# A change to a kernel

A Trainium2 kernel in Tile. Each change is traced through the code before it is run; then its result is given, and at the end why.

## The inputs

From the reference program:

~~~python
D_MODEL = 1024
BATCH = 1
SEQ = 1024
DEPTH = 2
DEC_BATCH = 1
DEC_SEQ = 256
PAST_LEN = 128
HEAD_DIM = 64
A_HEADS = 4
A_VDIM = 2 * HEAD_DIM
B_HEADS = 4
C_HEADS = 4
MEM_TOKENS = 256
GRID_W = 64
NA_ROWS = 8
NA_COLS = 16
T5_BUCKETS = 32
T5_MAX_DIST = 128
Q_BLOCK = 128
D_FF = 2816
CONV_WIDTH = 3
EPS = 1e-6
A_QK = A_HEADS * HEAD_DIM
A_V = A_HEADS * A_VDIM
B_W = B_HEADS * HEAD_DIM
C_W = C_HEADS * HEAD_DIM
MIX_WIDTH = A_V + B_W + C_W
IN_SPLITS = (A_QK, A_QK, A_QK, A_QK, A_V, B_W, B_W, B_W, C_W)
IN_WIDTH = 4 * A_QK + A_V + 3 * B_W + C_W
kernel_name = 'hymba_diff_natten_mem_encoder'
_drawn_inputs = setup_inputs
def setup_inputs(seed: int = 0) -> dict:
    key = jax.random.key(seed)
    ks = jax.random.split(key, 32)
    nrm = jax.random.normal
    f32 = jnp.float32
    def gain(k, shape):
        return 1.0 + 0.02 * nrm(k, shape, f32)
    return {
        'x_prompt': nrm(ks[0], (BATCH, SEQ, D_MODEL), f32),
        'x_sample': nrm(ks[1], (DEC_BATCH, DEC_SEQ, D_MODEL), f32),
        'mem_prompt': nrm(ks[2], (BATCH, MEM_TOKENS, D_MODEL), f32),
        'mem_sample': nrm(ks[3], (DEC_BATCH, MEM_TOKENS, D_MODEL), f32),
        'norm1_g': gain(ks[4], (DEPTH, D_MODEL)),
        'w_in': nrm(ks[5], (DEPTH, D_MODEL, IN_WIDTH), f32) * D_MODEL ** -0.5,
        'qn_a': gain(ks[6], (DEPTH, HEAD_DIM)),
        'kn_a': gain(ks[7], (DEPTH, HEAD_DIM)),
        'lam_q1': 0.1 * nrm(ks[8], (DEPTH, HEAD_DIM), f32),
        'lam_k1': 0.1 * nrm(ks[9], (DEPTH, HEAD_DIM), f32),
        'lam_q2': 0.1 * nrm(ks[10], (DEPTH, HEAD_DIM), f32),
        'lam_k2': 0.1 * nrm(ks[11], (DEPTH, HEAD_DIM), f32),
        'subln_g': gain(ks[12], (DEPTH, A_VDIM)),
        'rel_bias': 0.5 * nrm(ks[13], (T5_BUCKETS, A_HEADS), f32),
        'qn_b': gain(ks[14], (DEPTH, HEAD_DIM)),
        'kn_b': gain(ks[15], (DEPTH, HEAD_DIM)),
        'na_bias': 0.5 * nrm(ks[16], (DEPTH, B_HEADS, 2 * NA_ROWS - 1, 2 * NA_COLS - 1), f32),
        'mem_g': gain(ks[17], (DEPTH, D_MODEL)),
        'w_mem_kv': nrm(ks[18], (DEPTH, D_MODEL, 2 * C_W), f32) * D_MODEL ** -0.5,
        'qn_c': gain(ks[19], (DEPTH, HEAD_DIM)),
        'kn_c': gain(ks[20], (DEPTH, HEAD_DIM)),
        'w_out': nrm(ks[21], (DEPTH, MIX_WIDTH, D_MODEL), f32) * MIX_WIDTH ** -0.5,
        'norm2_g': gain(ks[22], (DEPTH, D_MODEL)),
        'w_up': nrm(ks[23], (DEPTH, D_MODEL, 2 * D_FF), f32) * D_MODEL ** -0.5,
        'conv_w': nrm(ks[24], (DEPTH, CONV_WIDTH, 2 * D_FF), f32) * CONV_WIDTH ** -0.5,
        'conv_b': 0.01 * nrm(ks[25], (DEPTH, 2 * D_FF), f32),
        'w_down': nrm(ks[26], (DEPTH, D_FF, D_MODEL), f32) * D_FF ** -0.5,
    }
def setup_inputs(seed=0):
    import zlib
    import numpy as np
    out = dict(_drawn_inputs(seed))
    spreads = {}
    factors = {'qn_a': 4.185,
     'kn_a': 4.14,
     'lam_q1': 2.99,
     'subln_g': 3.866,
     'qn_b': 8.0,
     'kn_b': 8.0,
     'mem_g': 8.0,
     'qn_c': 8.0,
     'kn_c': 8.0,
     'norm2_g': 3.002,
     'conv_b': 5.872}
    for name, (base, spread) in spreads.items():
        noise = np.random.default_rng([zlib.crc32(name.encode()), seed]).standard_normal(out[name].shape)
        drawn = base * np.exp(spread * noise) if base else spread * noise
        out[name] = __import__('jax').numpy.asarray(drawn.astype(out[name].dtype))
    for name, factor in factors.items():
        out[name] = (out[name] * factor).astype(out[name].dtype)
    return out
~~~

## The kernel

This version passes the check below. Parts that the changes do not touch are left out, as marked.

~~~python
import itertools
import math
from contextlib import ExitStack
import numpy as np
import concourse.bass as bass
import concourse.tile as tile
from concourse import mybir
from concourse._compat import with_exitstack
F32 = mybir.dt.float32
F32R = mybir.dt.float32r
I32 = mybir.dt.int32
AF = mybir.ActivationFunctionType
# ... lines 13 to 18 left out
KD = 8
NFF = 22
# ... lines 21 to 26 left out
G_FF = 28
G_MEM = G_FF + 3 * NFF
NG = G_MEM + 4
V_N1, V_N2, V_NM, V_QK, V_SUB, V_CONV = 0, 16, 32, 48, 60, 62
# ... lines 31 to 33 left out
CH = ((256, 4, 0, 0), (512, 2, 0, 2), (512, 2, 512, 6))
# ... lines 35 to 56 left out
):
# ... lines 58 to 63 left out
    pool = ctx.enter_context(tc.tile_pool(name="slots", bufs=NSLOT))
# ... lines 65 to 67 left out
    pp1 = ctx.enter_context(tc.tile_pool(name="pp1", bufs=4, space=PSUM))
    dram = ctx.enter_context(tc.tile_pool(name="scratch", bufs=1, space=DRAM))
    def slot(shape=(1024,), dt=F32, n="s"):
# ... lines 71 to 78 left out
        return pp1.tile([128, *shape], F32, tag="p1", name=nm(n))
# ... lines 80 to 121 left out
    for l in range(L):
# ... lines 123 to 127 left out
        order += [(l, G_FF), (l, G_FF + 1)]
        for j in range(1, NFF + 1):
            up = [(l, G_FF + 3 * j + i) for i in range(2)] if j < NFF else []
            if j == NFF - 1:
                up.reverse()
            order += up[:1] + [(l, G_FF + 3 * j - 1)] + up[1:]
# ... lines 134 to 141 left out
    def w_split(eng=pol):
        i = ws["sp"]
        if ws["ld"] <= i:
            w_load()
        r = raws.pop(i)
        h, lo = slot(dt=F32R, n="wh"), slot(dt=F32R, n="wl")
        copy(h, r)
        eng.tensor_tensor(out=lo, in0=r, in1=f32(h), op=OP.subtract)
        hls[i] = (h, lo)
        ws["sp"] += 1
    def w_ahead(n_split, n_load):
        while ws["sp"] < min(ws["gt"] + n_split, len(order)):
            w_split()
        while ws["ld"] < min(ws["sp"] + n_load, len(order)):
            w_load()
    def w_get(l, g, n_split=1, n_load=2):
        i = ws["gt"]
        assert order[i] == (l, g), (order[i], l, g)
        while ws["sp"] <= i:
            w_split()
        ws["gt"] += 1
        w_ahead(n_split, n_load)
        return hls.pop(i)
# ... lines 165 to 176 left out
    def norm_sq(acc, t, i):
        s = slot(t.shape[1:], n="sq")
        act(out=flat(s), in_=flat(t), func=AF.Square)
        def half(x):
            a = x.shape[1] // 2
            dve.tensor_tensor(out=x[:, 0:a], in0=x[:, 0:a], in1=x[:, a:2 * a], op=OP.add)
            return x[:, 0:a]
        def add():
            x = s
            if t.shape[1] == 4 or i == 3:
                x = half(s)
            if not acc:
                acc.append(x)
            else:
                (pol if now else dve).tensor_tensor(out=acc[0], in0=acc[0], in1=x, op=OP.add)
                if t.shape[1] == 4 or i == 2:
                    acc[0] = half(acc[0])
        now = i == 1 and t.shape[1] == 2
        if now:
            add()
        return (lambda: None) if now else add
    def norm_a(xt):
        acc = []
        for i, t in enumerate(xt):
            norm_sq(acc, t, i)()
        return acc
    def norm_root(acc, T, r=None):
        nt = T // 128
        ps = P1(n="pn")
        x = acc[0][:, 0]
# ... lines 207 to 219 left out
    def norm_parts(xt, st, T, g0, hs, ls, every=4):
        rs = []
        def tile(i):
            def f():
                t = xt[i]
# ... lines 225 to 233 left out
                hs.append(h)
                ls.append(lo)
            return f
        return [lambda: rs.append(norm_spread(st(), T))] + [tile(i) for i in range(len(xt))]
    def norm_stat(acc, T, rs):
        nt = T // 128
        st = norm_root(acc, T, rs)
# ... lines 241 to 248 left out
    def gain_tile(t, i, g0, hs, ls, beside=False):
        a = t.shape[1]
        h, lo = slot(t.shape[1:], F32R, n="hh"), slot(t.shape[1:], F32R, n="hl")
        g = [vcol(g0 + a * i + j) for j in range(a)]
        if beside:
            y = slot(t.shape[1:], n="xg")
            for j in range(a):
                act(out=y[:, j], in_=t[:, j], func=AF.Copy, scale=g[j])
            copy(flat(h), flat(y))
            pol.tensor_tensor(out=flat(lo), in0=flat(y), in1=f32(flat(h)), op=OP.subtract)
        else:
            for j in range(a):
                act(out=h[:, j], in_=t[:, j], func=AF.Copy, scale=g[j])
            for j in range(a):
                dve.scalar_tensor_tensor(out=lo[:, j], in0=t[:, j], scalar=g[j], in1=f32(h[:, j]),
                                         op0=OP.mult, op1=OP.subtract)
        hs.append(h)
        ls.append(lo)
    def gain_split(xt, g0):
        hs, ls = [], []
        for i, t in enumerate(xt):
            gain_tile(t, i, g0, hs, ls)
# ... lines 271 to 325 left out
    def lambdas():
# ... lines 327 to 331 left out
        dve.tensor_reduce(out=e[:, 0:4], in_=pr.rearrange("p a b c -> p (a b) c"), op=OP.add, axis=AX.X)
# ... lines 333 to 377 left out
    def mem_norm(l):
# ... lines 379 to 383 left out
        def sq():
            d["acc"] = norm_a(d["mt"])
        def stat():
            d["spread"] = norm_stat(d["acc"], 512, rsx[:, l, 10:14])
# ... lines 388 to 390 left out
    def mem_products(l, due):
# ... lines 392 to 394 left out
        for i in range(2):
            wh, wl = w_view(w_get(l, G_MEM + i, 2, 2), 8)
# ... lines 397 to 400 left out
            sq.append(qk_square(ps, 512))
        g = [w_view(w_get(l, G_MEM + 2 + i, 2, 2), 4) for i in range(2)]
# ... lines 403 to 434 left out
    def load_x(src, c):
        T, a, _, i0 = CH[c]
        ts = []
        for i in range(KD // a):
            t = slot((a, T), n="x")
            dma(out=flat(t), in_=src[i0 + i])
            ts.append(t)
# ... lines 442 to 445 left out
    def v_units(l, u, g, H, c):
# ... lines 447 to 450 left out
        def unit(tp):
            ps = []
            def f():
                ps.append(P1((2, 256), n="pv"))
                for t in range(2):
                    for k in range(KD):
                        wh, wl = g[k // 4]
                        t1 = 128 * (2 * tp + t)
                        ah, al = fk(H[0], c, k)[:, t1:t1 + 128], fk(H[1], c, k)[:, t1:t1 + 128]
# ... lines 460 to 462 left out
            def e():
                if not vt:
                    vt.append(slot((4, 256), n="vt"))
# ... lines 466 to 473 left out
    def v_get(l, u):
        return [w_view(w_get(l, 2 * u + i, 0 if u != 1 else 1, 1), 4) for i in range(2)]
    def v_begin(l, H):
        g = v_get(l, 2)
        units = v_units(l, 2, g, H, 0)
        units[0][0]()
        early[l] = (g, units)
    def projections(l, H, er, hook):
# ... lines 482 to 484 left out
        def due(at, f):
            later.append((at, next(count), f))
# ... lines 487 to 497 left out
        for c in range(3):
            for i, u in enumerate(us):
                if len(g) == i:
                    g.append(v_get(l, u))
                hook("v", 2 * c + i)
                units = v_units(l, u, g[i], H, c) if c or i or not begun else begun[1]
# ... lines 504 to 517 left out
        for i, (name, p, kind) in enumerate(COLS):
# ... lines 519 to 523 left out
            wh, wl = w_view(w_get(l, G_COL + i, 2 if i == 13 else 1, 2), 8)
            z = slot(n="z")
            grp["z"].append(z)
            for c in (1, 0, 2):
                T, _, t0, _ = CH[c]
                ps = P1(n="pc")
                for k in range(KD):
                    mm3(ps[:, :T], wh[:, k], wl[:, k], fk(H[0], c, k), fk(H[1], c, k), k == 0, k == KD - 1)
# ... lines 532 to 571 left out
        for c in range(3):
            hook("v", 8 + c)
            for k, (f, e) in enumerate(v_units(l, 1, g, H, c)):
# ... lines 575 to 592 left out
    def pipe(steps, filler):
        ticks = {}
        for t, st in enumerate(steps):
            for place, lag, f in st:
                ticks.setdefault(t + lag, []).append((place, t, f))
# ... lines 598 to 609 left out
    def softmax4(st, src, p):
        dve.tensor_reduce(out=st[:, 0:4], in_=src, op=OP.min, axis=AX.X)
        for i in range(4):
            expo(p[:, i], src[:, i], st[:, i:i + 1], st[:, 4 + i:5 + i])
    def panel_step(qk, bias, v_ap, osb):
        d = {}
        def s0():
# ... lines 617 to 628 left out
            dve.tensor_reduce(out=st[:, 0:4], in_=src, op=OP.min, axis=AX.X)
# ... lines 630 to 652 left out
    def c_steps(l, osb, S):
# ... lines 654 to 687 left out
        for p in range(2):
# ... lines 689 to 691 left out
            for qb in range(0, 8, 2):
# ... lines 693 to 695 left out
                st.append(panel_step(qk, None, v_ap(0), lambda p=p, qb=qb: osb[6 + p][0][:, qb:qb + 2, :]))
# ... lines 697 to 699 left out
            st.append(panel_step(qk, None, v_ap(1), lambda p=p: osb[6 + p][1]))
            out.append((prep(p), st))
        return out
    def b_step(i, p, osb, S):
# ... lines 704 to 711 left out
        def s0():
# ... lines 713 to 715 left out
            for hd in range(2):
# ... lines 717 to 728 left out
                d["p"].append(s)
# ... lines 730 to 733 left out
        def s1():
            d["at"] = []
            for hd in range(2):
# ... lines 737 to 746 left out
                d["at"].append(at)
            if nkt == 5:
                for hd in range(2):
                    dve.tensor_copy(d["at"][hd][0:64, 4], p5[0:64, hd])
# ... lines 751 to 762 left out
    def b_steps(l, osb, S):
        def prep(p):
            r = {}
            cp = dve.tensor_copy if p else copy
            def load(hd, i):
                def f():
# ... lines 769 to 778 left out
                    if i == 0:
# ... lines 780 to 784 left out
                        S["bt", p].append((bt, bi))
# ... lines 786 to 788 left out
            def split(hd, i):
                def f():
                    t = r.pop((hd, i))
                    if i == 0:
# ... lines 793 to 795 left out
                        S["bs", p].append(sp)
# ... lines 797 to 803 left out
        for p in range(2):
# ... lines 805 to 812 left out
            out.append((prep(p), st))
        return out
    def a_step(l, h, qb, osb, S):
# ... lines 816 to 818 left out
        def half(c):
            st = d["st"]
            H = S["a", h]
            q, (kh, kl) = H["q"][c], H["k"][c]
# ... lines 823 to 826 left out
            d["p"].append(p)
            m, bl = st[:, c:c + 1], st[:, 2 + c:3 + c]
            ml, mr = st[:, 4 + c:5 + c], st[:, 6 + c:7 + c]
            if hi < 1024:
                dve.tensor_reduce(out=mr, in_=ps[:, hi:], op=OP.min, axis=AX.X)
            if lo:
                dve.tensor_reduce(out=ml, in_=ps[:, :lo], op=OP.min, axis=AX.X)
# ... lines 834 to 872 left out
    def a_sample(l, h, osb, S):
        d = {}
        def s0():
            st = stats()
            H = S["a", h]
            sp, kl, tb = H["sp"], H["skl"], S["tb"][h // 2][:, h % 2]
# ... lines 879 to 916 left out
    def a_prep(l, h, osb, S):
        p, r0 = h // 2, 64 * (h % 2)
        H = S["a", h] = {"q": [None, None], "k": [None, None]}
        r = {}
        cp = copy if h else dve.tensor_copy
        def load_s():
# ... lines 923 to 935 left out
            H["vs"] = vs
        def split_s():
# ... lines 938 to 942 left out
            H.update(sp=sp, skl=kl)
        def load(n):
            def f():
                if n == "q1":
                    H["va"] = slot((8, 128), n="va")
                    dma(out=H["va"], in_=vd[l][p][2:10, :, 128 * (h % 2):128 * (h % 2) + 128].rearrange("t p n -> p t n"))
# ... lines 949 to 951 left out
        def split(n):
            def f():
# ... lines 954 to 956 left out
                H[n[0]][int(n[1]) - 1] = x[0] if n[0] == "q" else x
# ... lines 958 to 995 left out
    def out_pieces(l, stage, MIX, X, src):
# ... lines 997 to 999 left out
        def piece(gi, c, m0, nm_):
            T, a, _, i0 = CH[c]
            def f():
                if gi not in hold:
                    hold[gi] = [x.rearrange("p (m k n) -> p m k n", m=nmc, k=len(ks)) for x in w_get(l, G_OUT + g0 + gi, 1, 1)]
# ... lines 1005 to 1012 left out
                if X[c][m // a] is None:
                    X[c][m // a] = slot((a, T), n="x")
                    dma(out=flat(X[c][m // a]), in_=src[i0 + m // a])
                x = X[c][m // a][:, m % a:m % a + nm_]
# ... lines 1017 to 1024 left out
                if stage < 2 and (m + nm_) % a == 0:
                    xt, i = X[c][m // a], i0 + m // a
                    X[c][m // a] = None
                    stores.append(lambda: dma(out=xd[i], in_=flat(xt)))
# ... lines 1029 to 1031 left out
        for gi in range(n):
            for c in range(3):
                for m0 in range(0, nmc, 2 if c == 0 else 1):
                    pieces.append((gi, c, piece(gi, c, m0, 2 if c == 0 else 1)))
        return pieces
    def ff_up(H, w):
        wh, wl = w_view(w, 8)
        z = {}
        def piece(c, k0, k1):
            def f():
# ... lines 1042 to 1049 left out
                for k in range(k0, k1):
                    mm3(o, wh[:, k], wl[:, k], fk(H[0], c, k), fk(H[1], c, k), k == 0, k == KD - 1)
# ... lines 1052 to 1056 left out
    def ff_conv(l, t, z, a, s):
        w0, w1, w2, b = [vcol(V_CONV + (l * 44 + t) * 4 + i) for i in range(4)]
        out = []
        for acc, c, n in ((a, 1, 1024), (s, 0, 256)):
            def src(c=c):
                return z[0][:, :256] if c == 0 else flat(z[1])
            def f(acc=acc, n=n, src=src):
                act(out=acc, in_=src(), func=AF.Identity, scale=w1, bias=b)
                dve.scalar_tensor_tensor(out=acc[:, 1:n], in0=src()[:, 0:n - 1], scalar=w0, in1=acc[:, 1:n],
                                         op0=OP.mult, op1=OP.add)
            def g(acc=acc, n=n, src=src):
                dve.scalar_tensor_tensor(out=acc[:, 0:n - 1], in0=src()[:, 1:n], scalar=w2, in1=acc[:, 0:n - 1],
# ... lines 1069 to 1071 left out
    def ff_act(av, sv, ag, sg, au, silu=False):
        out = []
        for a, g, n in ((av, ag, 1024), (sv, sg, 256)):
# ... lines 1075 to 1082 left out
            out.append(f)
# ... lines 1084 to 1104 left out
    def ff_down(X, *parts):
        out = []
        for c in range(3):
            T, a, t0, _ = CH[c]
            def step(c, m0, n, T=T, a=a, t0=t0):
                def f():
# ... lines 1111 to 1117 left out
                    x = X[c][m0 // a][:, m0 % a:m0 % a + n]
# ... lines 1119 to 1123 left out
    def layer(l, H, er, hook, tail):
        S = {"tb": [None, None]}
# ... lines 1126 to 1143 left out
        projections(l, H, er, hk)
        mark(nc, f"att{l}")
        MIX = [[[None] * (KD // CH[c][1]) for c in range(3)] for _ in range(2)]
        X = [[None] * (KD // CH[c][1]) for c in range(3)]
# ... lines 1148 to 1150 left out
        for h in range(4):
            steps.append(a_sample(l, h, osb, S))
            steps += [a_step(l, h, qb, osb, S) for qb in range(8)]
        at = {}
        def on(t, f):
            at.setdefault(t, []).append(f)
# ... lines 1157 to 1171 left out
        add(t_a + 3, lambda: [(2600, f) for _, _, f in out_pieces(l, 0, MIX, X, xin if l == 0 else xd)])
# ... lines 1173 to 1186 left out
        add(ta[2] + 6, lambda: [(1300, f) for _, _, f in out_pieces(l, 1, MIX, X, xd)])
        last = {}
        def drop():
# ... lines 1190 to 1194 left out
            last["p"] = out_pieces(l, 2, MIX, X, xd)
# ... lines 1196 to 1219 left out
        def nb(c):
            H2[0][c], H2[1][c] = [], []
            return norm_parts(X[c], lambda: st[c], CH[c][0], V_N2 + 8 * l, H2[0][c], H2[1][c], 4)
# ... lines 1223 to 1225 left out
        for c in (1, 2):
            for i in range(len(X[c])):
                X[c][i] = slot((CH[c][1], CH[c][0]), n="x")
                dma(out=flat(X[c][i]), in_=xd[CH[c][3] + i])
        roots(2, 6, 10)()
        scale((2, 2), (3, 2), eng=None)()
        fin = [f for _, f in done((2, 2), (3, 2))]
        n1, n2, n0 = nb(1), nb(2), nb(0)
        at = {5: fin[:1], 6: fin[1:], 10: [lambda: nr(1)], 13: n1[:2], 14: n1[2:3],
              15: [lambda: w_ahead(2, 1)] + n1[3:4], 17: n1[4:]}
        i = 0
        adds = []
        for c in (1, 2, 0):
            mine = [f for _, cc, f in pcs if cc == c]
            st[c] = []
            per = len(mine) // len(X[c])
            for k, f in enumerate(mine):
                f()
                while adds:
                    adds.pop()()
                if k % per == per - 1:
                    adds.append(norm_sq(st[c], X[c][k // per], k // per))
                for g in at.get(i, ()):
                    g()
                i += 1
        MIX = None
        mark(nc, f"ffn{l}")
        pend = []
        def flush(k=1):
            for _ in range(k):
                if pend:
                    pend.pop(0)()
        au_prev, dn = None, []
        for j in range(NFF):
            t0 = G_FF + 3 * j
            end = j == NFF - 1
            av, sv = slot(n="av"), small()
            if end:
                break
            pv, zv = ff_up(H2, w_get(l, t0, 1, 1))
            if j == 0:
                pg, zg = ff_up(H2, w_get(l, t0 + 1, 1, 1))
                cv = ff_conv(l, j, zv, av, sv)
                for f in pv[:1] + [lambda: nr(2)] + pv[1:2] + adds + pv[2:4] + pg[:1] + n2[:3] + \
                        pg[1:2] + [lambda: nr(0)] + n2[3:4] + pg[2:3] + n2[4:] + pg[3:4]:
                    f()
                for f in pv[4:5] + n0 + pv[5:8] + cv[:2] + pg[4:8] + pv[8:] + cv[2:] + pg[8:]:
                    f()
            else:
                for i, f in enumerate(pv):
                    f()
                    flush(1)
                cv = ff_conv(l, j, zv, av, sv)
                pend += cv
                wd = w_get(l, G_FF + 3 * (j - 1) + 2, 1, 1)
                dn = ff_down(X, (wd, au_prev))
                pg, zg = ff_up(H2, w_get(l, t0 + 1, 1, 1))
                for i, f in enumerate(pg):
                    f()
                    flush(1)
                    for _ in range(2):
                        if dn:
                            dn.pop(0)()
            ag, sg = slot(n="ag"), small()
            au_prev = {}
            pend += ff_conv(l, 22 + j, zg, ag, sg) + ff_act(av, sv, ag, sg, au_prev)
        pg, zg = ff_up(H2, w_get(l, t0 + 1, 1, 1))
        for f in pg[8:] + pg[:8]:
            f()
            flush(1)
        ag, sg = slot(n="ag"), small()
        cv = ff_conv(l, 22 + j, zg, ag, sg)
        pend += cv[2:] + [lambda: act(out=sg, in_=sg, func=AF.Silu)] + cv[:2] + [lambda: act(out=ag, in_=ag, func=AF.Silu)]
        wd = w_get(l, t0 - 1, 1, 1)
        dn = ff_down(X, (wd, au_prev))[:12]
        pv, zv = ff_up(H2, w_get(l, t0, 1, 1))
        au = {}
        cv, ac = ff_conv(l, j, zv, av, sv), ff_act(av, sv, ag, sg, au, True)
        for i, f in enumerate(pv[8:] + pv[:8]):
            f()
            if i == 1:
                pend += cv[2:] + ac[1:]
            flush(1)
# ... lines 1309 to 1315 stand in the diff
        for i, f in enumerate(late[:4]):
            flush(1)
            f()
            tail(X, 0, i)
            if dn:
                dn.pop(0)()
        for f in dn:
            f()
        for i, f in enumerate(late[4:]):
            f()
            tail(X, 1 + i // 8, i % 8)
    with tc.manual_schedule():
        dma(out=vc, in_=vec)
        X = [[]]
        for k in range(2):
            t = slot((4, 256), n="x")
            dma(out=flat(t), in_=xin[k])
            X[0].append(t)
            w_load()
        prologue()
        to_sel = constants()
        w_ahead(0, 4)
        X += [load_x(xin, c) for c in (1, 2)]
        state = {}
        def fresh():
            state["H"] = [[[] for _ in range(3)] for _ in range(2)]
            state["er"], state["spread"] = slot(n="er"), {}
            state["acc"] = [[] for _ in range(3)]
        def stat1(c, l):
            T, _, t0, _ = CH[c]
            b0 = (0, 2, 6)[c]
            state["spread"][c] = norm_stat(state["acc"][c], T, rsx[:, l, b0:b0 + T // 128])
        def rows(c):
            state["spread"].pop(c)(state["er"], ROW[c])
        def tables(what, i, l):
            if what == "v":
                if i == 0:
                    state["mem"] = mem_norm(l)
                if i in (0, 3, 4, 5):
                    state["mem"][(0, 3, 4, 5).index(i)]()
                if i == 3 or i == 5:
                    w_ahead(i // 2, 1)
            if what == "stat":
                stat1(i, l)
            if what == "col" and i == 0:
                na_rows(l)
            if what == "col" and 6 <= i < 10:
                na_load(l, i - 6)
            if what == "col" and 8 <= i < 12:
                na_mask(l, i - 8)
            if what == "col" and i in (1, 2, 3):
                rows(i - 1)
        def hook0(what, i):
            if what == "v" and i < 3:
                c = i
                if c:
                    for k, t in enumerate(X[c]):
                        gain_tile(t, k, V_N1, state["H"][0][c], state["H"][1][c])
                state["acc"][c] = norm_a(X[c])
            if (what, i) == ("col", 3):
                lambdas()
                t5_load()
            if (what, i) == ("col", 5):
                t5_table()
            tables(what, i, 0)
# ... lines 1381 to 1386 stand in the diff
                        dma(out=yout[CH[c][3] + i // 2], in_=flat(X[c][i // 2]))
                    return
                if (c, i) == (0, 0):
# ... lines 1390 to 1400 stand in the diff
                        v_begin(l + 1, state["H"])
            return tail
        def hook1(what, i):
            tables(what, i, 1)
        fresh()
        for l in range(L):
            if l == 0:
                for k, t in enumerate(X[0]):
                    gain_tile(t, k, V_N1, state["H"][0][0], state["H"][1][0])
                    w_split(dve)
                to_sel()
            layer(l, state["H"], state["er"], (hook0, hook1)[l], make_tail(l))
def _layout(inputs):
    a = {k: np.asarray(v) for k, v in inputs.items()}
    f = np.float32
    def feat(xp, xs):
        out = np.empty((10, 128, 1024), f)
        xs = xs.T.reshape(2, 4, 128, 256).transpose(0, 2, 1, 3)
        out[0:2] = xs.reshape(2, 128, 1024)
        for c in range(2):
            xc = xp[512 * c:512 * c + 512].T.reshape(4, 2, 128, 512).transpose(0, 2, 1, 3)
            out[2 + 4 * c:6 + 4 * c] = xc.reshape(4, 128, 1024)
        return out
    xin = feat(a["x_prompt"][0], a["x_sample"][0])
    mem = np.concatenate([a["mem_prompt"][0], a["mem_sample"][0]], 0)
    memin = mem.T.reshape(4, 2, 128, 512).transpose(0, 2, 1, 3).reshape(4, 128, 1024)
    def col(w, c):
        return w[:, c:c + 128].reshape(8, 128, 128).transpose(1, 0, 2).reshape(128, 1024)
    def vunit(w, c):
        return w[:, c:c + 256].reshape(2, 4, 128, 256).transpose(0, 2, 1, 3).reshape(2, 128, 1024)
    gran = np.empty((L, NG, 128, 1024), f)
    for l in range(L):
        wi = a["w_in"][l]
        for u, c in enumerate((1024, 1280, 2048)):
            gran[l, 2 * u:2 * u + 2] = vunit(wi, c)
        base = {"q1": 0, "q2": 256, "k1": 512, "k2": 768, "qb": 1536, "kb": 1792, "qc": 2304}
        for i, (name, p, _) in enumerate(COLS):
            gran[l, G_COL + i] = col(wi, base[name] + 128 * p)
        wo = a["w_out"][l].reshape(8, 128, 8, 128)
        for g0, n, nmc, ks in OUT_ST:
            for g in range(n):
                w = wo[list(ks)][:, :, g * nmc:g * nmc + nmc]
                gran[l, G_OUT + g0 + g] = w.transpose(1, 2, 0, 3).reshape(128, 1024)
        for j in range(NFF):
            gran[l, G_FF + 3 * j] = col(a["w_up"][l], 128 * j)
            gran[l, G_FF + 3 * j + 1] = col(a["w_up"][l], 2816 + 128 * j)
            gran[l, G_FF + 3 * j + 2] = a["w_down"][l][128 * j:128 * j + 128]
        gran[l, G_MEM] = col(a["w_mem_kv"][l], 0)
        gran[l, G_MEM + 1] = col(a["w_mem_kv"][l], 128)
        gran[l, G_MEM + 2:G_MEM + 4] = vunit(a["w_mem_kv"][l], 256)
    vec = np.zeros((128, VEC_W), f)
    for l in range(L):
        vec[:, V_N1 + 8 * l:V_N1 + 8 * l + 8] = a["norm1_g"][l].reshape(8, 128).T
        vec[:, V_N2 + 8 * l:V_N2 + 8 * l + 8] = a["norm2_g"][l].reshape(8, 128).T
        vec[:, V_NM + 8 * l:V_NM + 8 * l + 8] = a["mem_g"][l].reshape(8, 128).T
        for i, n in enumerate(("qn_a", "kn_a", "qn_b", "kn_b", "qn_c", "kn_c")):
            vec[:, V_QK + 6 * l + i] = np.tile(a[n][l], 2)
        vec[:, V_SUB + l] = a["subln_g"][l]
        for t in range(44):
            o = V_CONV + (l * 44 + t) * 4
            vec[:, o:o + 3] = a["conv_w"][l][:, 128 * t:128 * t + 128].T
            vec[:, o + 3] = a["conv_b"][l][128 * t:128 * t + 128]
    lamv = np.stack([a["lam_q1"], a["lam_q2"], a["lam_k1"], a["lam_k2"]])
    cst = np.zeros((128, CST_W), f)
    cst[:, C_ID:C_ID + 128] = np.eye(128)
    cst[:, C_ONE:C_ONE + 128] = 1.0
    cols = np.arange(64)
    lo = np.clip(cols - 8, 0, 48)
    win = (cols[None, :] >= lo[:, None]) & (cols[None, :] < lo[:, None] + 16)
    cst[:, C_MASK:C_MASK + 64] = np.tile(np.where(win, 0.0, BIG), (2, 1))
    for i in range(4):
        for hd in range(2):
            cst[64 * hd:64 * hd + 64, C_SUM + 70 + hd] = 1.0
            for r in (0, 32, 64, 96):
                cst[r + 2 * i + hd, C_BC + 128 * i + 64 * hd:C_BC + 128 * i + 64 * hd + 64] = 1.0
    onehot = np.zeros((32, 512), f)
    for n in range(512):
        rp = n - 255
        m = abs(rp)
        b = m if m < 8 else 7 + sum(m >= t for t in (8, 12, 16, 23, 32, 46, 64, 91))
# ... lines 1481 to 1485 left out
def kernel(**inputs):
# ... lines 1487 to 1493 left out
    for name in _INS:
        x = np.ascontiguousarray(laid[name])
        arrays[f"in_{name}_dram"] = x
        args.append(nc.dram_tensor(f"in_{name}_dram", x.shape, _mybir.dt.from_np(x.dtype), kind="ExternalInput").ap())
    args.append(nc.dram_tensor("out_0_dram", (10, 128, 1024), F32, kind="ExternalOutput").ap())
# ... lines 1499 to 1506 left out
~~~

## The check

Each version is built for the chip and then run in the instruction-level simulator with its race detector on. The run must end, and the outputs must be finite and agree with the reference within bounds. A version can fail by a data race, a semaphore race, a deadlock, NaN or inf, wrong values, a read of memory that it has not written, or a refusal by the build. The simulator fills memory that was never written with NaN and refuses most reads of bytes that still belong to an earlier tile. Tile gives a tile its slot at its first write; tiles of one tag take their slots in the order in which the code first writes them, while other ready work may be reordered; a deadlock over slots is found when the kernel is built.

## Change 1, to the kernel above

~~~diff
--- before.py
+++ after.py
@@ -1309,7 +1309,7 @@
             if i > 1 and len(dn) > 6:
                 dn.pop(0)()
         pend += ff_end(l, j, zv, av, ag, au)
-        wd2 = w_get(l, G_FF + 3 * (NFF - 1) + 2, 4, 1)
+        wd2 = w_get(l, G_FF + 3 * (NFF - 1) + 2, 0, 1)
         late = ff_down(X, (wd2, au))[:12] + ff_down(X, (wd, au_prev), (wd2, au))[12:]
         while len(pend) > 4:
             flush(1)
@@ -1381,6 +1381,9 @@
         def make_tail(l):
             last = l == L - 1
             late = []
+            def begin(c, k):
+                gain_tile(X[c][k], k, V_N1 + 8 * (l + 1), state["H"][0][c], state["H"][1][c], c > 0)
+                late.append(norm_sq(state["acc"][c], X[c][k], k))
             def tail(X, c, i):
                 if last:
                     if i % 2 == 1:
@@ -1390,11 +1393,15 @@
                     fresh()
                 while late:
                     late.pop(0)()
+                if c == 1 and i in (0, 2):
+                    begin(0, i // 2)
+                if c == 1 and i in (1, 3, 5, 6):
+                    w_split()
                 if i % 2 == 1:
                     k = i // 2
                     dma(out=xd[CH[c][3] + k], in_=flat(X[c][k]))
-                    gain_tile(X[c][k], k, V_N1 + 8 * (l + 1), state["H"][0][c], state["H"][1][c], c > 0)
-                    late.append(norm_sq(state["acc"][c], X[c][k], k))
+                    if c:
+                        begin(c, k)
                     if (c, i) == (2, 7):
                         late.pop()()
                     if (c, i) == (1, 7):
~~~

### Trace

1. The diff, hunk by hunk.
- Hunk 1: `wd2 = w_get(..., 4, 1)` becomes `w_get(..., 0, 1)`. It touches the counters `ws` and the `wh`, `wl` and raw tiles of the slot pool.
- Hunk 2: a new closure `begin(c, k)` in `make_tail`, beside `tail(X, c, i)`. It makes `hh`, `hl` and sometimes `xg` through `gain_tile`, and `sq` through `norm_sq`. It indexes `X`, `state["H"]` and `state["acc"]`.
- Hunk 3: `begin(0, i // 2)` at c = 1, i = 0 and 2; `w_split()` at c = 1, i = 1, 3, 5, 6; the two inline calls replaced by `if c: begin(c, k)`.

2. Weight counters. Let the `wd2` index be n. On entry `gt` = n; `w_get` raises `gt` to n+1 with `sp` at n+1 or more.
- Before, `w_ahead(4, 1)` brought `sp` to n+5 and `ld` to n+6.
- Now `w_ahead(0, 1)` splits nothing new and loads until `ld` is at least `sp`+1. If the earlier look-ahead `w_get(l, t0, 1, 1)` already split index n, `sp` is n+1 here and `ld` is n+2.
- The four `w_split()` calls at (1,1), (1,3), (1,5), (1,6) give `sp` = n+5. The second and later ones meet `if ws["ld"] <= i: w_load()`, so a raw tile always exists to pop.

3. Is anything fetched before its split? `v_begin` stands at `(c, i) == (1, 7)`, after the fourth split at (1,6). Its `v_get(l, 2)` makes two `w_get` calls with `n_split` 0, and `w_get` has `while ws["sp"] <= i: w_split()` as well. Both pairs are present. For the last layer `tail` returns under `if last:` before any new `w_split`, so the order list is not overrun. The counters are sound.

4. Order of the tail calls. `late[:4]` gives tail(0, 0..3); the other sixteen give (1, 0..7) and (2, 0..7). `CH[0]` has a = 4, so chunk 0 has two tiles, and the c = 0 steps are finished at (0,3). By position, starting them at (1,0) and (1,2) is late enough, and `v_begin` at (1,7) finds two entries in `H[0][0]`.

5. Do the delayed adds get mixed up? At (1,0) `begin(0,0)` appends an add; (1,1) runs it, then `begin(1,0)` appends. At (1,2) that runs and `begin(0,1)` appends. At (1,3) that runs, then `begin(1,1)` meets `now` in `norm_sq`, whose immediate add finds `acc[1]` already filled. At (2,7) the list holds one entry for `late.pop()()`. The accumulators keep their order.

6. Names in the new closure. Which `X` does `begin` read? The old lines stood inside `def tail(X, c, i)`, where `X` is the parameter, filled from `tail(X, 0, i)` in `layer`. `def begin(c, k):` has no such parameter and is not nested inside `tail`; it is its sibling. Python resolves `X` there in the scopes around `make_tail`. No assignment to `X` is printed in `make_tail`. The next scope is the kernel body, with `X = [[]]`, `X[0].append(t)` and `X += [load_x(xin, c) for c in (1, 2)]`.

   So `X` in `begin` is the list of ten tiles loaded from `xin` at the start. `layer` builds its own list: `X = [[None] * (KD // CH[c][1]) for c in range(3)]`, local to `layer`, and nothing printed copies it outward.

7. Does this raise a Python error? The outer list has 2, 4 and 4 tiles, with shapes (4, 256) and (2, 512), the same shapes as the layer's. `begin(0, 0..1)`, `begin(1, 0..3)` and `begin(2, 0..3)` all index legally, so tracing goes on quietly with the wrong objects.

8. What would the values be? `gain_tile` would scale the original input with the layer 1 norm gain, and the squares would be those of the original input. Meanwhile `dma(out=xd[...], in_=flat(X[c][k]))` in `tail` still stores the true layer 0 output. Layer 1's projections would then work from the raw input, which would give finite but wrong results if the program could be built.

9. Can it be built? The input tiles were last read in layer 0 by `hook0`: `gain_tile(t, ...)` and `norm_a(X[c])` during the "v" hooks. Their slots were free from then on. A tile's release depends on all its accessors, and the new accessors stand at the end of layer 0's feed-forward part. All ten tiles therefore keep their slots through attention and the whole FFN of layer 0. The existing code saves exactly this space: `out_pieces` reloads `xin` into new `x` slots, stages below 2 store to `xd`, and the chunks are read back before the FFN.

10. Live slots in a middle FFN trip, j = 10, one slot being 1024 fp32, 4 KiB per partition.
- The layer's own `X`: 2 + 4 + 4 = 10.
- `H2` high and low: 20. Sum 30.
- Weights: an up pair, a down pair, one pair split ahead and at least one raw: about 7. Sum 37.
- `av`, `ag`, the products in `au_prev` as high and low, and overlap with the next trip: about 5 to 7. Sum 42 to 44.
- Ten retained input tiles: 52 to 54.

   The Trainium skill gives about 208 KiB usable per partition, that is 52 slots of 4 KiB with nothing else allocated. The vector table (62 + 88·4 = 414 floats), `cst`, the small tiles and others also need room. `NSLOT` itself is left out, but it must be below 52.

11. Could the wait resolve itself? The input tiles are released only after `begin` at (1,0) onwards. Those instructions follow the FFN on their engines under `tc.manual_schedule()`, and the FFN needs slots those tiles hold. A first write of a later tile waits for a release that lies behind it in program order. That is a cycle over slots, found when the kernel is built. The attention phase, full of `slot` tiles, may close it even earlier.

12. Weighing. The counters, splits and delayed adds hold. The fault is the capture of the outer `X` by `begin`. It has two effects: slots pinned through layer 0, which should end in a slot deadlock at build, and wrong layer 1 activations, seen only if the pool has ten spare slots. The first is met earlier and the budget points strongly to it; wrong values are the fallback. The forecast is a deadlock.

Verdict before the run: it deadlocks (chance of passing: 3 in 100).

### Result

The version deadlocked.

~~~text
DeadlockException: Deadlock detected!
Tile pq418_3122 (needed by I-3123, InstMatmult from kernel.py::313) is waiting for a slot of tag 'p1' of pool 'pp1' (bufs=4); all of that tag's slots are held by pq416_3108, pq417_3111, pv399_2958, pv414_3056.
Tile hr398_2955 (needed by I-2956, InstDMACopy from kernel.py::582) is waiting for a slot of tag 's' of pool 'slots' (bufs=48); all of that tag's slots are held by bt395_2948, bt396_2949, er16_179, hh40_301, hh42_307, hh44_313, hh46_319, hh54_391, hh56_397, hh58_403, hh60_409, hl41_302, hl43_308, hl45_314, hl47_320, hl55_392, hl57_398, hl59_404, hl61_410, hr394_2943, hr397_2952, qo378_2849, vb392_2939, wh368_2805, wh370_2809, wh389_2934, wl369_2806, wl371_2810, wl390_2935, wr373_2815, x10_167, x11_169, x12_171, x13_173, x14_175, x15_177, x1_140, x3_144, x8_163, x9_165, z280_2166, z300_2306, z3 [cut]
If the tiles on a line above must be live at the same time, raise bufs= for their tag or give some of them another tag.
  line 1506, in kernel: with _tile.TileContext(nc) as tc:
~~~

## Trying a fix

Steps 6, 9 and 11 found it. The `hr398_2955` line's `slots` list (bufs=48) shows the ten prompt and sample input tiles `x1_140`, `x3_144` and `x8_163` to `x15_177` still held. `begin` must receive `tail`'s `X`; both calls need it.

~~~diff
--- before.py
+++ after.py
@@ -1382,5 +1382,5 @@
             last = l == L - 1
             late = []
-            def begin(c, k):
+            def begin(X, c, k):
                 gain_tile(X[c][k], k, V_N1 + 8 * (l + 1), state["H"][0][c], state["H"][1][c], c > 0)
                 late.append(norm_sq(state["acc"][c], X[c][k], k))
@@ -1395,5 +1395,5 @@
                     late.pop(0)()
                 if c == 1 and i in (0, 2):
-                    begin(0, i // 2)
+                    begin(X, 0, i // 2)
                 if c == 1 and i in (1, 3, 5, 6):
                     w_split()
@@ -1402,5 +1402,5 @@
                     dma(out=xd[CH[c][3] + k], in_=flat(X[c][k]))
                     if c:
-                        begin(c, k)
+                        begin(X, c, k)
                     if (c, i) == (2, 7):
                         late.pop()()
~~~

With the layer's own tiles passed in, the ten input tiles are released after layer 0's v hooks, so attention regains ten slots, and layer 1 reads layer 0's output. The remaining risk is the tail: two chunk 0 tiles live until (1, 3), but eight weight tiles of the four splits now come later than before. Counters, accumulator order and the early `v_begin` were checked in steps 2 to 5, so a pass is likely. Chance of passing: 88 in 100.

The patched version passed the check.

The pass confirms that handing tail's `X` to `begin` removes the deadlock; the split and load counts were not tested apart from it, and the patched version was not run on a chip. The patch cures the fault and gives up no part of the change. The forecast's "two chunk 0 tiles live until (1, 3)" is off: `gain_tile` and the Square in `norm_sq` last read them at (1, 0) and (1, 2).

## Why change 1 failed

A slot returns only after all accessors of its tile, and here an accessor stood in program order behind tiles that needed the slot. The accessor rule is the builder's release rule, and the jam is the message's. In the first kernel the same reads stood inside `tail`, where `X` was the parameter; that protected them.

On a chip. The build stops while the instructions are being ordered, so no program exists and nothing reaches a chip.

The trace in hindsight. The forecast was right, and by the right cause. Step 6 decided it; steps 9 and 11 carried it to pinned slots and a cycle, and they hold. Steps 2 to 5, which found the counters, the call order and the delayed adds sound, agree with the pass.

Step 10's totals rested on left-out lines and on estimates, and the FFN trip it counted was not where the build stopped. The pool has 48 slots, within its "below 52", and the stuck tile comes before that trip, as step 11 allowed with "even earlier".

Step 8's second effect, layer 1 fed from the raw input, was never run, since the build stopped first. The patched version does not have it, because `begin` now reads tail's `X`.

To carry over. When lines move out of a function into a sibling closure, look up every name that was a parameter or a local: if an outer variable of the same name exists, the code can still trace but reads other tiles and keeps their slots until that late read.
